# A change to a kernel

A Trainium2 kernel in Tile for eight cores. Each change is traced through the code before it is run; then its result is given, and at the end why.

## The inputs

From the reference program:

~~~python
D_MODEL = 1024
BATCH = 1
SEQ = 1024
DEPTH = 1
CHUNK = 64
D_MIX = D_MODEL
N_MIXERS = 4
GROUP_W = D_MIX // N_MIXERS
POOL_CH = GROUP_W
POOL_WINDOWS = (2, 4, 8, 16)
POOL_GROUPS = len(POOL_WINDOWS)
POOL_GROUP_CH = POOL_CH // POOL_GROUPS
SGU_CH = GROUP_W
SGU_HEADS = 4
SGU_HEAD_CH = SGU_CH // SGU_HEADS
SGU_BLOCK = 128
SCONV_CH = GROUP_W
SCONV_WIDTH = 3
SSD_INNER = GROUP_W
SSD_HEADDIM = 64
SSD_HEADS = SSD_INNER // SSD_HEADDIM
SSD_GROUPS = 2
SSD_STATE = 128
SSD_CONV = 4
SSD_CHUNK = CHUNK
SSD_BC = SSD_GROUPS * SSD_STATE
SSD_CONV_CH = SSD_INNER + 2 * SSD_BC
IN_COLS = POOL_CH + 2 * SGU_CH + 3 * SCONV_CH + 2 * SSD_INNER + 2 * SSD_BC + SSD_HEADS
D_FF = ((8 * D_MODEL + 3 * 256 - 1) // (3 * 256)) * 256
EPS = 1e-6
kernel_name = 'hybrid_parallel_head_group_streaming_encoder'
_first_inputs = setup_float32
_narrow_inputs = setup_float32
~~~

The reference program's inputs, by name, type and shape, before any split over the cores:

~~~text
x: bfloat16 [1, 1024, 1024]
norm_mix_g: bfloat16 [1, 1024]
w_in: bfloat16 [1, 1024, 2564]
pool_w: bfloat16 [1, 4, 64, 64]
pool_b: bfloat16 [1, 256]
pool_scale: bfloat16 [1, 256]
sgu_ln_g: bfloat16 [1, 256]
sgu_ln_b: bfloat16 [1, 256]
sgu_w: bfloat16 [1, 4, 128, 128]
sgu_b: bfloat16 [1, 4, 128]
sconv_w: bfloat16 [1, 3, 256]
ssd_conv_w: bfloat16 [1, 4, 768]
ssd_conv_b: bfloat16 [1, 768]
ssd_dt_bias: bfloat16 [1, 4]
ssd_a_log: bfloat16 [1, 4]
ssd_d: bfloat16 [1, 4]
ssd_norm_g: bfloat16 [1, 256]
w_out: bfloat16 [1, 1024, 1024]
norm_ffn_g: bfloat16 [1, 1024]
w_gate: bfloat16 [1, 1024, 2816]
w_up: bfloat16 [1, 1024, 2816]
w_down: bfloat16 [1, 2816, 1024]
final_norm_g: bfloat16 [1024]
~~~

## The kernel

This version passes the check below.

~~~python
import numpy as np
import ml_dtypes
from concourse import bass, mybir
BF = mybir.dt.bfloat16
F32 = mybir.dt.float32
ACT = mybir.ActivationFunctionType
OP = mybir.AluOpType
AX = mybir.AxisListType
EPS = 1e-6
FF = 352
FT = ((0, 128), (128, 256), (256, 352))
def input_shard_spec():
    mesh = ("core_a", "core_b", "hbm")
    return {
        "w_gate": (None, None, mesh),
        "w_up": (None, None, mesh),
        "w_down": (None, mesh, None),
    }
def _tables():
    band = np.zeros((8, 144, 4, 128), np.float32)
    for p in range(8):
        for g, win in enumerate((2, 4, 8, 16)):
            for l in range(128):
                cnt = min(p * 128 + l + 1, win)
                for j in range(win):
                    t = 16 + l - j
                    if p == 0 and t < 16:
                        continue
                    band[p, t, g, l] += 1.0 / cnt
                band[p, 16 + l, g, l] -= 1.0
    tab = np.zeros((8, 80), np.float32)
    for p in range(8):
        for q in range(8):
            for r in range(8):
                if q < r < p:
                    tab[p, q * 8 + r] = 1.0
            tab[p, 64 + q] = 0.0 if q < p else -1e30
        tab[p, 72] = 1.0 if p > 0 else 0.0
    blk = np.kron(np.eye(16, dtype=np.float32), np.ones((8, 8), np.float32))
    return blk, band.astype(ml_dtypes.bfloat16), tab
def kernel(tc, ins, outs):
    nc = tc.nc
    out = outs[0]
    pe, act, dve, pool, sp = nc.tensor, nc.scalar, nc.vector, nc.gpsimd, nc.sync
    G8 = [list(range(8))]
    blk_np, band_np, tab_np = _tables()
    blk_d = nc.inline_tensor(blk_np, name="blk_tab")
    band_d = nc.inline_tensor(band_np, name="band_tab")
    tab_d = nc.inline_tensor(tab_np, name="core_tab")
    from contextlib import ExitStack
    es = ExitStack()
    with es:
        cst = es.enter_context(tc.sbuf_pool(name="cst", bufs=1))
        wk = es.enter_context(tc.sbuf_pool(name="wk", bufs=1))
        psA = es.enter_context(tc.psum_pool(name="psA", bufs=4))
        psS = es.enter_context(tc.psum_pool(name="psS", bufs=2))
        psH = es.enter_context(tc.psum_pool(name="psH", bufs=2))
        def st(shape, dt, name):
            return wk.tile(shape, dt, name=name)
        def bank(name="bank"):
            return psA.tile([128, 512], F32, name=name, tag="bank")
        def sbank(name="sbank", dt=F32):
            return psS.tile([128, 512 if dt == F32 else 1024], dt, name=name, tag="sbank")
        w_in = ins["w_in"]
        def wcols(name, lo, hi, eng):
            t = cst.tile([128, 8, hi - lo], BF, name=name, tag=name)
            eng.dma_start(out=t[:], in_=w_in[0, :, lo:hi].rearrange("(k p) c -> p k c", p=128))
            return t
        ag = st([128, 8, 132], F32, "ag")
        ag0 = [st([128, 8, 8, 16], BF, f"ag0_{h}") for h in range(2)]
        agc = [None] + [st([128, 8, 8, 32], BF, f"agc{c}") for c in range(1, 4)]
        rec = [st([128, 8, 128], BF, f"rec{m}") for m in range(8)]
        og = st([128, 8, 1024], BF, "og")
        cc = es.enter_context(tc.collective(
            replica_groups=G8, sems=22,
            shared_outs=[t[:] for t in [ag] + ag0 + agc[1:] + rec + [og]]))
        sems = list(cc.sems)
        es.enter_context(tc.manual_schedule())
        def bcast(dst, src, sem, **kw):
            inc = cc.remote_dma_broadcast_einops(dst, src, remote_sem=sem, **kw)
            cc.wait_inc(sem, inc, acquire=[dst])
        def gate(dma, on):
            tc.add_manual_dep(dma.ins, on.ins.name,
                              mybir.DependencyInfo(mybir.DependencyClass.Sync, mybir.DependencyReason.DATA),
                              reason="gate")
        warm = cst.tile([128, 512], BF, name="warm")
        dve.memset(warm[:], 0.0)
        pid = sp.partition_id()
        wS = cst.tile([128, 8, 772], BF, name="wS", tag="wS")
        w_in_r = w_in[0, :, :].rearrange("(k p) c -> p k c", p=128)
        act.dma_start(out=wS[:, 0:4, 512:772], in_=w_in_r[:, 0:4, 2304:2564])
        prmA = cst.tile([32, 128], BF, name="prmA")
        act.dma_start(out=prmA[0:8, :], in_=ins["norm_mix_g"][0, :].rearrange("(k p) -> k p", p=128))
        act.dma_start(out=prmA[8:32, :], in_=ins["ssd_conv_w"][0, :, :].rearrange("t (j p) -> (t j) p", p=128))
        act.preload_act_table_set("natural_log_exp_and_others")
        x_in = ins["x"]
        xo = st([128, 1024], BF, "xo")
        sp.dma_start(out=xo[:], in_=x_in[0, bass.ds(pid * 128, 128), :])
        xh = st([16, 1024], BF, "xh")
        sp.dma_start(out=xh[:], in_=x_in[0, bass.ds(((pid + 7) % 8) * 128 + 112, 16), :])
        tab = cst.tile([128, 80], F32, name="tab")
        sp.dma_start(out=tab[:], in_=tab_d[bass.ds(pid, 1), :].partition_broadcast(128))
        sp.dma_start(out=wS[:, 4:8, 512:772], in_=w_in_r[:, 4:8, 2304:2564])
        sp.dma_start(out=wS[:, :, 256:512], in_=w_in_r[:, :, 2048:2304])
        sp.dma_start(out=wS[:, :, 0:256], in_=w_in_r[:, :, 1792:2048])
        cbrow = cst.tile([128, 768], BF, name="cbrow")
        dve.memset(cbrow[:], 0.0)
        sp.dma_start(out=cbrow[0:1, :], in_=ins["ssd_conv_b"][0:1, :])
        wZ = wcols("wZ", 1536, 1792, sp)
        wP = wcols("wP", 0, 256, sp)
        bando = cst.tile([128, 4, 128], BF, name="bando")
        sp.dma_start(out=bando[:], in_=band_d[bass.ds(pid, 1), 16:144, :, :].rearrange("a t g l -> (a t) g l"))
        bandh = cst.tile([128, 4, 128], BF, name="bandh")
        dve.memset(bandh[:], 0.0)
        sp.dma_start(out=bandh[0:16, :, :], in_=band_d[bass.ds(pid, 1), 0:16, :, :].rearrange("a t g l -> (a t) g l"))
        wV = wcols("wV", 512, 768, sp)
        lng = cst.tile([128, 256], BF, name="lng")
        sp.dma_start(out=lng[:], in_=ins["sgu_ln_g"][0:1, :].partition_broadcast(128))
        lnb = cst.tile([128, 256], BF, name="lnb")
        sp.dma_start(out=lnb[:], in_=ins["sgu_ln_b"][0:1, :].partition_broadcast(128))
        sgw = cst.tile([128, 4, 128], BF, name="sgw")
        sp.dma_start(out=sgw[:], in_=ins["sgu_w"][0, :, :, :].rearrange("h i j -> i h j"))
        sgb = cst.tile([128, 128], BF, name="sgb")
        dve.memset(sgb[:], 0.0)
        sp.dma_start(out=sgb[0:4, :], in_=ins["sgu_b"][0, :, :])
        wU = wcols("wU", 256, 512, sp)
        wC = cst.tile([128, 8, 768], BF, name="wC", tag="wC")
        sp.dma_start(out=wC[:, :, 256:512], in_=w_in_r[:, :, 1024:1280])
        idf = cst.tile([128, 128], F32, name="idf")
        pool.memset(idf[:], 1.0)
        pool.affine_select(idf[:], idf[:], pattern=[[-1, 128]], compare_op=OP.is_equal, fill=0.0, base=0, channel_multiplier=1)
        idb = cst.tile([128, 128], BF, name="idb")
        pool.tensor_copy(idb[:], idf[:])
        tri = cst.tile([128, 128], F32, name="tri")
        pool.memset(tri[:], 1.0)
        pool.affine_select(tri[:], tri[:], pattern=[[1, 128]], compare_op=OP.is_ge, fill=0.0, base=0, channel_multiplier=-1)
        selh = cst.tile([128, 4, 64], BF, name="selh")
        pool.memset(selh[:], 1.0)
        pool.affine_select(selh[:], selh[:], pattern=[[-1, 4], [0, 64]], compare_op=OP.is_equal, fill=0.0, base=0, channel_multiplier=1)
        b4 = cst.tile([128, 12], BF, name="b4")
        pool.dma_start(out=b4[:, 0:4], in_=ins["ssd_dt_bias"][0:1, :].partition_broadcast(128))
        pool.dma_start(out=b4[:, 4:8], in_=ins["ssd_a_log"][0:1, :].partition_broadcast(128))
        pool.dma_start(out=b4[:, 8:12], in_=ins["ssd_d"][0:1, :].partition_broadcast(128))
        ones = cst.tile([128, 128], BF, name="ones")
        dve.memset(ones[:], 1.0)
        mhalf = cst.tile([128, 2], F32, name="mhalf")
        dve.memset(mhalf[:], -0.5)
        epsc = cst.tile([128, 1], F32, name="epsc")
        dve.memset(epsc[:], EPS)
        pw = cst.tile([128, 2, 128], BF, name="pw")
        dve.memset(pw[:], 0.0)
        xp = st([128, 2, 2, 128], BF, "xp")
        dve.memset(xp[:], 0.0)
        xph = st([128, 2, 2, 128], BF, "xph")
        dve.memset(xph[:], 0.0)
        vnb = st([128, 2, 2, 128], BF, "vnb")
        dve.memset(vnb[:], 0.0)
        def warm_pe(n, name):
            w = psH.tile([128, 512], F32, name=name, tag="ph")
            for _ in range(n):
                pe.matmul(w[:], warm[:, 0:128], warm[:], start=True, stop=True)
        warm_pe(5, "warm0")
        ppsA = sbank("ppsA", BF)
        pe.transpose(ppsA[:, 0:32], prmA[:], idb[0:32, 0:32])
        warm_pe(7, "warm1")
        prmT = cst.tile([128, 32], F32, name="prmT")
        dve.tensor_copy(prmT[:], ppsA[:, 0:32])
        dgw = cst.tile([128, 24, 128], BF, name="dgw")
        taps = [t * 6 + j for j in (2, 3, 0, 1, 4, 5) for t in range(4)]
        def diag_dve(i):
            dve.tensor_scalar(dgw[:, i, :], idb[:], prmT[:, 8 + i:9 + i], None, OP.mult)
        def diag_act(i):
            act.activation(dgw[:, i, :], idb[:], ACT.Copy, scale=prmT[:, 8 + i:9 + i])
        for i in taps[0:6]:
            pool.tensor_scalar(dgw[:, i, :], idb[:], prmT[:, 8 + i:9 + i], None, OP.mult)
        prmB = cst.tile([20, 128], BF, name="prmB")
        for r, nm in ((0, "norm_ffn_g"), (14, "pool_b"), (16, "pool_scale"), (18, "ssd_norm_g")):
            n = 8 if r == 0 else 2
            pool.dma_start(out=prmB[r:r + n, :], in_=ins[nm][0, :].rearrange("(k p) -> k p", p=128))
        pool.dma_start(out=prmB[8:14, :], in_=ins["sconv_w"][0, :, :].rearrange("t (j p) -> (t j) p", p=128))
        for g in range(4):
            o = (g % 2) * 64
            pool.dma_start(out=pw[o:o + 64, g // 2, o:o + 64], in_=ins["pool_w"][0, g, :, :])
        sqj = st([128, 1024], BF, "sqj")
        sqk = st([128, 512], BF, "sqk")
        ss = st([128, 2], F32, "ss")
        ssh = st([16, 2], F32, "ssh")
        act.activation(sqj[:, 0:512], xo[:, 0:512], ACT.Square, scale=1.0 / 32.0, accum_out=ss[:, 0:1])
        dve.scalar_tensor_tensor(sqk[:], xo[:, 512:1024], 1.0 / 1024.0, xo[:, 512:1024], OP.mult, OP.mult, accum_out=ss[:, 1:2])
        dve.tensor_scalar(ss[:, 1:2], ss[:, 1:2], EPS, None, OP.add)
        rs = st([128, 1], F32, "rs")
        act.activation(rs[:], ss[:, 0:1], ACT.Ln, bias=ss[:, 1:2])
        act.activation(rs[:], rs[:], ACT.Exp, scale=-0.5)
        act.activation(sqj[0:16, 512:1024], xh[:, 0:512], ACT.Square, scale=1.0 / 32.0, accum_out=ssh[:, 0:1])
        dg = st([128, 128], BF, "dg")
        dve.scalar_tensor_tensor(sqk[0:16, :], xh[:, 512:1024], 1.0 / 1024.0, xh[:, 512:1024], OP.mult, OP.mult, accum_out=ssh[:, 1:2])
        dve.tensor_scalar(ssh[:, 1:2], ssh[:, 1:2], EPS, None, OP.add)
        dve.tensor_scalar(dg[:], idf[:], rs[:, 0:1], None, OP.mult)
        rsh = st([16, 1], F32, "rsh")
        act.activation(rsh[:], ssh[:, 0:1], ACT.Ln, bias=ssh[:, 1:2])
        act.activation(rsh[:], rsh[:], ACT.Exp, scale=-0.5)
        dgh = st([16, 16], BF, "dgh")
        dve.tensor_scalar(dgh[:], idf[0:16, 0:16], rsh[:, 0:1], tab[0:16, 72:73], OP.mult, OP.mult)
        for i in taps[6:8]:
            diag_dve(i)
        hnT = st([128, 8, 144], BF, "hnT")
        pts = []
        for i in range(2):
            pt = bank("pt")
            pts.append(pt)
            for k in range(4):
                pe.matmul(pt[:, k * 128:(k + 1) * 128], xo[:, (i * 4 + k) * 128:(i * 4 + k + 1) * 128], dg[:], start=True, stop=True)
        pth = bank("pth")
        for k in range(8):
            pe.matmul(pth[:, k * 16:(k + 1) * 16], xh[:, k * 128:(k + 1) * 128], dgh[:], start=True, stop=True)
        for k in range(4):
            act.activation(hnT[:, k, 16:144], pts[0][:, k * 128:(k + 1) * 128], ACT.Copy, scale=prmT[:, k:k + 1])
        dve.tensor_tensor(hnT[:, 4:8, 16:144], pts[1][:].rearrange("p (k c) -> p k c", k=4),
                          prmT[:, 4:8].unsqueeze(2).to_broadcast([128, 4, 128]), OP.mult)
        dve.tensor_tensor(hnT[:, :, 0:16], pth[:, 0:128].rearrange("p (k c) -> p k c", k=8),
                          prmT[:, 0:8].unsqueeze(2).to_broadcast([128, 8, 16]), OP.mult)
        for i in taps[8:11]:
            diag_act(i)
        for i in taps[11:14]:
            diag_dve(i)
        warm_pe(2, "warm1b")
        pdt = sbank("pdt")
        for k in range(8):
            pe.matmul(pdt[:, 0:4], hnT[:, k, 16:144], wS[:, k, 768:772], start=(k == 0), stop=(k == 7))
        xbcT = st([128, 6, 144], BF, "xbcT")
        def proj2(j):
            pt = bank("ptp")
            for t in range(2):
                for k in range(8):
                    pe.matmul(pt[:, t * 144:(t + 1) * 144], wS[:, k, (j + t) * 128:(j + t + 1) * 128], hnT[:, k, :],
                              start=(k == 0), stop=(k == 7))
            return pt
        def evac2(eng_copy, j, pt):
            eng_copy(xbcT[:, j:j + 2, :], pt[:, 0:288].rearrange("p (j c) -> p j c", c=144))
        ptC = proj2(4)
        xdt = st([128, 4], F32, "xdt")
        dve.tensor_tensor(xdt[:], pdt[:, 0:4], b4[:, 0:4], OP.add)
        nab = st([128, 4], F32, "nab")
        dve.scalar_tensor_tensor(nab[:], xdt[:], -1.0, xdt[:], OP.mult, OP.min)
        u4 = st([128, 4], F32, "u4")
        act.activation(u4[:], nab[:], ACT.Exp)
        w4 = st([128, 4], F32, "w4")
        dve.tensor_scalar(w4[:], u4[:], 1.0, None, OP.add)
        ln4 = st([128, 4], F32, "ln4")
        act.activation(ln4[:], w4[:], ACT.Ln)
        aex = st([128, 4], F32, "aex")
        act.activation(aex[:], b4[:, 4:8], ACT.Exp)
        act.preload_act_table_set("exp_and_others")
        m4 = st([128, 4], F32, "m4")
        dve.tensor_scalar(m4[:], w4[:], 1.0, None, OP.is_equal)
        d4 = st([128, 4], F32, "d4")
        dve.scalar_tensor_tensor(d4[:], w4[:], -1.0, m4[:], OP.add, OP.add)
        q4 = st([128, 4], F32, "q4")
        dve.reciprocal(d4[:], d4[:])
        dve.tensor_tensor(q4[:], u4[:], d4[:], OP.mult)
        dve.tensor_tensor(ln4[:], ln4[:], m4[:], OP.add)
        r4 = st([128, 4], F32, "r4")
        dve.tensor_tensor(r4[:], ln4[:], q4[:], OP.mult)
        delta = st([128, 4], F32, "delta")
        dve.scalar_tensor_tensor(delta[:], xdt[:], 0.0, r4[:], OP.max, OP.add)
        dA = st([128, 4], F32, "dA")
        dve.scalar_tensor_tensor(dA[:], delta[:], -1.0, aex[:], OP.mult, OP.mult)
        deltaH = st([128, 4], F32, "deltaH")
        dve.tensor_scalar(deltaH[:], delta[:], 0.5, None, OP.mult)
        dH = st([128, 4], F32, "dH")
        dve.tensor_scalar(dH[:], b4[:, 8:12], 0.5, None, OP.mult)
        evac2(act.copy, 4, ptC)
        for i in taps[14:18]:
            diag_act(i)
        for i in taps[18:24]:
            diag_dve(i)
        ptB = proj2(2)
        evac2(dve.tensor_copy, 2, ptB)
        ptX = proj2(0)
        evac2(act.copy, 0, ptX)
        pac = sbank("pac")
        for h in range(4):
            pe.matmul(pac[:, h * 128:(h + 1) * 128], dA[:, h:h + 1].to_broadcast([128, 128]), tri[:], start=True, stop=True)
        pac3 = pac[:].rearrange("p (h l) -> p h l", h=4)
        acd = st([128, 4, 128], F32, "acd")
        acs = st([128, 4], F32, "acs")
        for h in range(4):
            dve.scalar_tensor_tensor(acd[:, h, :], pac3[:, h, :], 1.0, idf[:], OP.mult, OP.mult, accum_out=acs[:, h:h + 1])
        te = st([128, 4], F32, "te")
        dve.tensor_tensor(te[:], pac3[:, :, 127:128].squeeze(2), acs[:], OP.subtract)
        pay = st([128, 132], F32, "pay")
        dve.tensor_copy(pay[:, 128:132], pac3[:, :, 127:128].squeeze(2))
        xbcS = st([128, 6, 128], BF, "xbcS")
        def conv2(j):
            pc = bank("pc")
            for t in range(2):
                s = slice(t * 128, (t + 1) * 128)
                pe.matmul(pc[:, s], cbrow[:, (j + t) * 128:(j + t + 1) * 128], ones[:], start=True, stop=False)
                for k in range(4):
                    pe.matmul(pc[:, s], dgw[:, k * 6 + j + t, :], xbcT[:, j + t, 13 + k:141 + k], start=False, stop=(k == 3))
            return pc
        th = [st([128, 256], F32, f"th{i}") for i in range(3)]
        def silu2(j, pc):
            act.activation(th[j // 2][:], pc[:, 0:256], ACT.Tanh, scale=0.5)
            dve.scalar_tensor_tensor(xbcS[:, j:j + 2, :].rearrange("p j c -> p (j c)"), th[j // 2][:], 1.0, pc[:, 0:256], OP.add, OP.mult)
        pcB = conv2(2)
        pcX = conv2(0)
        ete = st([128, 4], F32, "ete")
        act.activation(ete[:], te[:], ACT.Exp)
        wst = st([128, 4], F32, "wst")
        silu2(2, pcB)
        dve.scalar_tensor_tensor(wst[:], ete[:], 0.25, delta[:], OP.mult, OP.mult)
        silu2(0, pcX)
        eac = st([128, 4], F32, "eac")
        act.activation(eac[:], acs[:], ACT.Exp)
        pz = bank("pz")
        for k in range(8):
            pe.matmul(pz[:, 0:256], hnT[:, k, 16:144], wZ[:, k, :], start=(k == 0), stop=(k == 7))
        ptr = sbank("ptr", BF)
        for j in (2, 3, 0, 1):
            pe.transpose(ptr[:, j * 128:(j + 1) * 128], xbcS[:, j, :], idb[:])
        brow = st([128, 256], BF, "brow")
        act.copy(brow[:], ptr[:, 256:512])
        xrow3 = ptr[:, 0:256].rearrange("p (h c) -> p h c", h=4)
        xw = st([128, 4, 64], BF, "xw")
        dve.tensor_tensor(xw[:], xrow3, wst[:].unsqueeze(2).to_broadcast([128, 4, 64]), OP.mult)
        xdtr = st([128, 4, 64], BF, "xdtr")
        dve.tensor_tensor(xdtr[:], xrow3, deltaH[:].unsqueeze(2).to_broadcast([128, 4, 64]), OP.mult)
        xd = st([128, 4, 64], BF, "xd")
        dve.tensor_tensor(xd[:], xrow3, dH[:].unsqueeze(2).to_broadcast([128, 4, 64]), OP.mult)
        pcC = conv2(4)
        pv = bank("pv")
        for k in range(8):
            pe.matmul(pv[:, 0:256], hnT[:, k, 16:144], wV[:, k, :], start=(k == 0), stop=(k == 7))
        pst = bank("pst")
        for g in range(2):
            pe.matmul(pst[:, g * 128:(g + 1) * 128], brow[:, g * 128:(g + 1) * 128],
                      xw[:, 2 * g:2 * g + 2, :].rearrange("p h c -> p (h c)"), start=True, stop=True)
        pay_i = act.copy(pay[:, 0:128].bitcast(BF), pst[:, 0:256])
        bcast(ag[:], pay[:], sems[0], repeat="R p f -> S p R f")
        sp.dma_start(out=wC[:, :, 512:768], in_=w_in_r[:, :, 1280:1536])
        gate(sp.dma_start(out=wC[:, :, 0:256], in_=w_in_r[:, :, 768:1024]), pay_i)
        wo = cst.tile([128, 8, 1024], BF, name="wo")
        for e in (0, 2, 4, 6):
            sp.dma_start(out=wo[:, e:e + 2, :], in_=ins["w_out"][0, e * 128:(e + 2) * 128, :].rearrange("(k p) c -> p k c", p=128))
        silu2(4, pcC)
        seg = st([128, 4, 128], F32, "seg")
        for h in range(4):
            act.activation(seg[:, h, :], pac3[:, h, :], ACT.Relu, scale=-1.0, bias=acs[:, h:h + 1])
        act.activation(seg[:], seg[:], ACT.Exp, scale=-1.0)
        zt = th[0]
        act.activation(zt[:], pz[:, 0:256], ACT.Tanh, scale=0.5)
        ppsB = sbank("ppsB", BF)
        pe.transpose(ppsB[:, 0:20], prmB[:], idb[0:20, 0:20])
        prmU = cst.tile([128, 20], F32, name="prmU")
        dve.tensor_copy(prmU[:], ppsB[:, 0:20])
        bsc = cst.tile([128, 2], F32, name="bsc")
        dve.tensor_tensor(bsc[:], prmU[:, 14:16], prmU[:, 16:18], OP.mult)
        ph = [psH.tile([128, 512], F32, name=f"ph{i}", tag="ph") for i in range(2)]
        qs = [slice(i * 256, (i + 1) * 256) for i in range(4)]
        for i in range(2):
            pe.matmul(ph[i][:, 0:256], idb[:], xo[:, qs[i]], start=True, stop=False)
        pp1 = bank("pp1")
        for k in range(8):
            pe.matmul(pp1[:, 0:256], hnT[:, k, 16:144], wP[:, k, :], start=(k == 0), stop=(k == 7))
        psc = sbank("psc")
        for g in range(2):
            pe.matmul(psc[:, g * 128:(g + 1) * 128], xbcS[:, 2 + g, :], xbcS[:, 4 + g, :], start=True, stop=True)
        bst = st([128, 6], F32, "bst")
        dve.bn_stats(bst[:], pv[:, 0:256])
        mv = st([128, 2], F32, "mv")
        dve.bn_aggr(mv[:], bst[:])
        rv = st([128, 1], F32, "rv")
        dve.tensor_scalar(rv[:], mv[:, 1:2], EPS, None, OP.add)
        pool.tensor_tensor(rv[:], rv[:], mhalf[:, 0:1], OP.pow)
        dgs = cst.tile([128, 6, 128], BF, name="dgs")
        for i in range(3):
            pool.tensor_scalar(dgs[:, i, :], idb[:], prmU[:, 8 + i:9 + i], None, OP.mult)
        zs = st([128, 256], F32, "zs")
        dve.scalar_tensor_tensor(zs[:], zt[:], 1.0, pz[:, 0:256], OP.add, OP.mult)
        sm = st([128, 2, 128], F32, "sm")
        for g in range(2):
            dve.scalar_tensor_tensor(sm[:, g, :], psc[:, g * 128:(g + 1) * 128], 0.25, tri[:], OP.mult, OP.mult)
        mt = st([128, 4, 128], BF, "mt")
        for g in range(2):
            dve.tensor_tensor(mt[:, 2 * g:2 * g + 2, :], seg[:, 2 * g:2 * g + 2, :],
                              sm[:, g:g + 1, :].to_broadcast([128, 2, 128]), OP.mult)
        eacq = st([128, 4], F32, "eacq")
        dve.tensor_scalar(eacq[:], eac[:], 0.25, None, OP.mult)
        ez = st([128, 4, 64], F32, "ez")
        pool.tensor_tensor(ez[:], zs[:].rearrange("p (h c) -> p h c", h=4),
                           eacq[:].unsqueeze(2).to_broadcast([128, 4, 64]), OP.mult)
        mixT = st([128, 8, 128], BF, "mixT")
        for k in range(8):
            pe.matmul(pp1[0:16, 256:512], hnT[:, k, 0:16], wP[:, k, :], start=(k == 0), stop=(k == 7))
        for o in range(2):
            act.copy(xp[:, :, o, o * 64:o * 64 + 64], pp1[:, 0:256].rearrange("p (t o c) -> p t o c", t=2, o=2)[:, :, o, :])
        for o in range(2):
            act.copy(xph[0:16, :, o, o * 64:o * 64 + 64], pp1[0:16, 256:512].rearrange("p (t o c) -> p t o c", t=2, o=2)[:, :, o, :])
        pwt = sbank("pwt", BF)
        for h in range(4):
            pe.transpose(pwt[:, h * 128:(h + 1) * 128], sgw[:, h, :], idb[:])
        wT = st([128, 4, 128], BF, "wT")
        act.copy(wT[:], pwt[:, 0:512].rearrange("p (h i) -> p h i", h=4))
        pool.memset(wT[64:128, :, 0:64], 0.0)
        pyd = sbank("pyd")
        for h in range(4):
            pe.matmul(pyd[:, h * 64:(h + 1) * 64], idb[:], xd[:, h, :], start=True, stop=False)
            pe.matmul(pyd[:, h * 64:(h + 1) * 64], mt[:, h, :], xdtr[:, h, :], start=False, stop=True)
        pu = bank("pu")
        for t in range(2):
            for k in range(8):
                pe.matmul(pu[:, t * 128:(t + 1) * 128], wU[:, k, t * 128:(t + 1) * 128], hnT[:, k, 16:144], start=(k == 0), stop=(k == 7))
        uT = st([128, 256], BF, "uT")
        act.copy(uT[:], pu[:, 0:256])
        ae = ag[:, :, 128:132]
        dq = st([128, 8, 4, 8], F32, "dq")
        tab3 = tab[:, 0:64].rearrange("p (q r) -> p q r", q=8)
        for h in range(4):
            dve.tensor_tensor(dq[:, :, h, :], tab3, ae[:, :, h].unsqueeze(1).to_broadcast([128, 8, 8]), OP.mult)
        wq = st([128, 8, 4], F32, "wq")
        dve.tensor_reduce(wq[:], dq[:], AX.X, OP.add)
        dve.tensor_tensor(wq[:], wq[:], tab[:, 64:72].unsqueeze(2).to_broadcast([128, 8, 4]), OP.add)
        act.activation(wq[:], wq[:], ACT.Exp)
        act.preload_act_table_set("natural_log_exp_and_others")
        vn = th[2]
        dve.tensor_scalar(vn[:], pv[:, 0:256], mv[:, 0:1], rv[:, 0:1], OP.subtract, OP.mult)
        ydz = st([128, 256], F32, "ydz")
        dve.scalar_tensor_tensor(ydz[:], pyd[:, 0:256], 0.5, zs[:], OP.mult, OP.mult)
        ws = st([128, 7, 4, 64], BF, "ws")
        for q in range(7):
            eng = pool if q in (3, 6) else dve
            eng.tensor_tensor(ws[:, q, :, :], ag[:, q, 0:128].bitcast(BF).rearrange("p (h c) -> p h c", h=4),
                              wq[:, q, :].unsqueeze(2).to_broadcast([128, 4, 64]), OP.mult)
        for i in range(3, 6):
            pool.tensor_scalar(dgs[:, i, :], idb[:], prmU[:, 8 + i:9 + i], None, OP.mult)
        dve.tensor_tensor(vn[:], vn[:], lng[:], OP.mult)
        for o in range(2):
            dve.tensor_tensor(vnb[:, :, o, o * 64:o * 64 + 64], vn[:].rearrange("p (t o c) -> p t o c", t=2, o=2)[:, :, o, :],
                              lnb[:].rearrange("p (t o c) -> p t o c", t=2, o=2)[:, :, o, :], OP.add)
        ppl = bank("ppl")
        for t in range(2):
            dst = ppl[:, t * 128:(t + 1) * 128]
            for o in range(2):
                pe.matmul(dst, xp[:, t, o, :], bando[:, 2 * t + o, :], start=(o == 0), stop=False)
                pe.matmul(dst, xph[:, t, o, :], bandh[:, 2 * t + o, :], start=False, stop=(o == 1))
        plT = st([128, 2, 128], BF, "plT")
        act.copy(plT[:], ppl[:, 0:256].rearrange("p (t l) -> p t l", t=2))
        pcc = bank("pcc")
        for t in range(2):
            for k in range(8):
                pe.matmul(pcc[:, t * 144:(t + 1) * 144], wC[:, k, 256 + t * 128:384 + t * 128], hnT[:, k, :], start=(k == 0), stop=(k == 7))
        ccs = st([128, 288], BF, "ccs")
        act.copy(ccs[:], pcc[:, 0:288])
        pch = bank("pch")
        for t in range(2):
            for k in range(8):
                pe.matmul(pch[:, t * 144:(t + 1) * 144], wC[:, k, 512 + t * 128:640 + t * 128], hnT[:, k, :], start=(k == 0), stop=(k == 7))
        pyo = sbank("pyo")
        for g in range(2):
            for n, q in enumerate((0, 1, 2, 4, 3, 5, 6)):
                pe.matmul(pyo[:, g * 128:(g + 1) * 128], xbcS[:, 4 + g, :],
                          ws[:, q, 2 * g:2 * g + 2, :].rearrange("p h c -> p (h c)"), start=(n == 0), stop=(n == 6))
        pya = bank("pya")
        for t in range(2):
            pe.matmul(pya[:, t * 128:(t + 1) * 128], pw[:, t, :], plT[:, t, :], start=True, stop=True)
        for t in range(2):
            act.activation(mixT[:, t, :], pya[:, t * 128:(t + 1) * 128], ACT.Identity, scale=prmU[:, 16 + t:17 + t], bias=bsc[:, t:t + 1])
        pcb = bank("pcb")
        for t in range(2):
            for k in range(8):
                pe.matmul(pcb[:, t * 128:(t + 1) * 128], wC[:, k, t * 128:(t + 1) * 128], hnT[:, k, 16:144], start=(k == 0), stop=(k == 7))
        pm = bank("pm")
        for t in range(2):
            dst = pm[:, t * 128:(t + 1) * 128]
            pe.matmul(dst, selh[:, 2 * t:2 * t + 2, :].rearrange("p h c -> p (h c)"), sgb[:], start=True, stop=False)
            for o in range(2):
                pe.matmul(dst, vnb[:, t, o, :], wT[:, 2 * t + o, :], start=False, stop=(o == 1))
        tcc = st([128, 2, 144], BF, "tcc")
        dve.tensor_tensor(tcc[:].rearrange("p t c -> p (t c)"), pch[:, 0:288], ccs[:], OP.mult)
        yz = st([128, 256], F32, "yz")
        dve.tensor_tensor(yz[:], pyo[:, 0:256], ez[:].rearrange("p h c -> p (h c)"), OP.mult)
        dve.tensor_tensor(yz[:], yz[:], ydz[:], OP.add)
        yj = th[1]
        ssy = st([128, 2], F32, "ssy")
        act.activation(yj[:, 128:256], yz[:, 128:256], ACT.Square, scale=128.0 ** -0.5, accum_out=ssy[:, 1:2])
        dve.scalar_tensor_tensor(yj[:, 0:128], yz[:, 0:128], 1.0 / 128.0, yz[:, 0:128], OP.mult, OP.mult, accum_out=ssy[:, 0:1])
        rsy = st([128, 2], F32, "rsy")
        act.activation(rsy[:], ssy[:], ACT.Ln, bias=epsc[:])
        act.activation(rsy[:], rsy[:], ACT.Exp, scale=-0.5)
        yn = st([128, 256], BF, "yn")
        dve.tensor_scalar(yn[:, 0:128], yz[:, 0:128], rsy[:, 0:1], None, OP.mult)
        act.activation(yn[:, 128:256], yz[:, 128:256], ACT.Copy, scale=rsy[:, 1:2])
        dve.tensor_tensor(mixT[:, 2:4, :].rearrange("p t l -> p (t l)"), pm[:, 0:256], uT[:], OP.mult)
        pcv = bank("pcv")
        for t in range(2):
            for j in range(3):
                pe.matmul(pcv[:, t * 128:(t + 1) * 128], dgs[:, j * 2 + t, :], tcc[:, t, 14 + j:142 + j], start=(j == 0), stop=(j == 2))
        cbs = st([128, 256], BF, "cbs")
        act.copy(cbs[:], pcb[:, 0:256])
        dve.tensor_tensor(mixT[:, 4:6, :].rearrange("p t l -> p (t l)"), pcv[:, 0:256], cbs[:], OP.mult)
        wgu = cst.tile([128, 2, 8, FF], BF, name="wgu", tag="wS")
        sp.dma_start(out=wgu[:, 0, :, :], in_=ins["w_gate"][0, :, :].rearrange("(k p) c -> p k c", p=128))
        sp.dma_start(out=wgu[:, 1, :, :], in_=ins["w_up"][0, :, :].rearrange("(k p) c -> p k c", p=128))
        ph += [sbank(f"ph{i}") for i in (2, 3)]
        for i in (2, 3):
            pe.matmul(ph[i][:, 0:256], idb[:], xo[:, qs[i]], start=True, stop=False)
        for e in range(6):
            if e == 2:
                pyt = psA.tile([128, 1024], BF, name="pyt", tag="bank")
                for g in range(2):
                    pe.transpose(pyt[:, g * 128:(g + 1) * 128], yn[:, g * 128:(g + 1) * 128], idb[:])
                dve.tensor_scalar(mixT[:, 6, :], pyt[:, 0:128], prmU[:, 18:19], None, OP.mult)
                act.activation(mixT[:, 7, :], pyt[:, 128:256], ACT.Copy, scale=prmU[:, 19:20])
            for i in range(4):
                pe.matmul(ph[i][:, 0:256], mixT[:, e, :], wo[:, e, qs[i]], start=False, stop=False)
        for i in range(4):
            for e in (6, 7):
                pe.matmul(ph[i][:, 0:256], mixT[:, e, :], wo[:, e, qs[i]], start=False, stop=(e == 7))
        hb = st([128, 1024], BF, "hb")
        ss2 = st([128, 4], F32, "ss2")
        for i in (0, 2, 3):
            act.activation(sqj[:, qs[i]], ph[i][:, 0:256], ACT.Square, scale=1.0 / 32.0, accum_out=ss2[:, i:i + 1])
        dve.tensor_copy(hb[:, qs[1]], ph[1][:, 0:256])
        dve.scalar_tensor_tensor(sqk[:, 0:256], hb[:, qs[1]], 1.0 / 1024.0, hb[:, qs[1]], OP.mult, OP.mult, accum_out=ss2[:, 1:2])
        dve.scalar_tensor_tensor(ss2[:, 0:1], ss2[:, 0:1], EPS, ss2[:, 1:2], OP.add, OP.add)
        dve.tensor_tensor(ss2[:, 1:2], ss2[:, 0:1], ss2[:, 2:3], OP.add)
        rs2 = st([128, 1], F32, "rs2")
        act.activation(rs2[:], ss2[:, 3:4], ACT.Ln, bias=ss2[:, 1:2])
        dve.tensor_copy(hb[:, qs[0]], ph[0][:, 0:256])
        act.activation(rs2[:], rs2[:], ACT.Exp, scale=-0.5)
        for i in (2, 3):
            act.copy(hb[:, qs[i]], ph[i][:, 0:256])
        act.preload_act_table_set("silu_and_others")
        dg2 = st([128, 128], BF, "dg2")
        dve.tensor_scalar(dg2[:], idf[:], rs2[:, 0:1], None, OP.mult)
        def warm_pe2(n, name):
            w = bank(name)
            for _ in range(n):
                pe.matmul(w[:], warm[:, 0:128], warm[:], start=True, stop=True)
        warm_pe2(4, "warm2")
        gT = st([128, 4, 8, 32], BF, "gT")
        pt2 = []
        for i in range(2):
            pt = bank("pt2")
            pt2.append(pt)
            for k in range(4):
                kk = i * 4 + k
                pe.matmul(pt[:, k * 128:(k + 1) * 128], hb[:, kk * 128:(kk + 1) * 128], dg2[:], start=True, stop=True)
        warm_pe2(7, "warm3")
        gT0 = st([128, 2, 8, 16], BF, "gT0")
        def g_scale(dst, i, lo, n):
            return dve.tensor_tensor(dst[:, i * 4:i * 4 + 4, :], pt2[i][:].rearrange("p (k r) -> p k r", k=4)[:, :, lo:lo + n],
                                     prmU[:, i * 4:i * 4 + 4].unsqueeze(2).to_broadcast([128, 4, n]), OP.mult)
        for h in range(2):
            for i in range(2):
                gT_i = g_scale(gT0[:, h, :, :], i, h * 16, 16)
        for i in range(2):
            g_scale(gT[:, 1, :, :], i, 32, 32)
        for kk in range(8):
            src = pt2[kk // 4][:, (kk % 4) * 128 + 64:(kk % 4) * 128 + 128].rearrange("p (c r) -> p c r", c=2)
            act.activation(gT[:, 2:4, kk, :], src, ACT.Copy, scale=prmU[:, kk:kk + 1])
        for h in range(2):
            bcast(ag0[h][:], gT0[:, h, :, :], sems[(1, 21)[h]], repeat="R p k r -> S p R k r")
        for c in range(1, 4):
            bcast(agc[c][:], gT[:, c, :, :], sems[1 + c], repeat="R p k r -> S p R k r")
        h1 = st([128, 1024], F32, "h1")
        for i in range(4):
            dve.tensor_copy(h1[:, qs[i]], ph[i][:, 0:256])
        wd = cst.tile([128, 3, 1024], BF, name="wd", tag="wC")
        for t, (lo, hi) in enumerate(FT):
            d = sp.dma_start(out=wd[0:hi - lo, t, :], in_=ins["w_down"][0, lo:hi, :])
            if t == 0:
                gate(d, gT_i)
        blk = cst.tile([128, 128], F32, name="blk")
        sp.dma_start(out=blk[:], in_=blk_d[:, :])
        gS = cst.tile([128, 128], BF, name="gS")
        sp.dma_start(out=gS[:], in_=ins["final_norm_g"][:].rearrange("(j n) -> j n", j=8).unsqueeze(0).to_broadcast([16, 8, 128]))
        res = st([128, 8, 128], F32, "res")
        for m in range(8):
            sp.dma_start(out=res[:, m, :], in_=h1[16 * m:16 * m + 16, :].rearrange("i (j n) -> i j n", j=8))
        ff = es.enter_context(tc.sbuf_pool(name="ff", bufs=3))
        hT = [st([128, 3, 2, 8, 16], BF, f"hT{c}") for c in range(4)]
        out_r = out[0, :, :].rearrange("(r m i) c -> m i r c", r=8, m=8)
        def rows_of(c, k, h=None):
            if c == 0:
                return ag0[h][:, :, k, :]
            if h is None:
                return agc[c][:, :, k, :]
            return agc[c][:, :, k, h * 16:h * 16 + 16]
        def gate_up(c, t):
            lo, hi = FT[t]
            pg = bank("pg")
            if c == 0:
                for h in range(2):
                    for w in range(2):
                        for k in range(8):
                            pe.matmul(pg[:, w * 256 + h * 128:w * 256 + h * 128 + 128], wgu[:, w, k, lo:hi], rows_of(0, k, h),
                                      start=(k == 0), stop=(k == 7))
                pat = "p (h r i) -> p h r i"
                dst = hT[c][:, t, :, :, :]
            else:
                for w in range(2):
                    for k in range(8):
                        pe.matmul(pg[:, w * 256:w * 256 + 256], wgu[:, w, k, lo:hi], rows_of(c, k), start=(k == 0), stop=(k == 7))
                pat = "p (r h i) -> p r h i"
                dst = hT[c][:, t, :, :, :].rearrange("p h r i -> p r h i")
            sg = ff.tile([128, 256], F32, name="sg")
            act.activation(sg[:], pg[:, 0:256], ACT.Silu)
            dve.tensor_tensor(dst, sg[:].rearrange(pat, r=8, h=2), pg[:, 256:512].rearrange(pat, r=8, h=2), OP.mult)
        rc = {}
        def line_up(c):
            rc[c] = cst.tile([128, 8, 256], BF, name=f"rc{c}", tag=("wZ", "wP", "wV", "wU")[c])
            for h in range(2):
                src = ag0[h][:] if c == 0 else agc[c][:, :, :, h * 16:h * 16 + 16]
                dve.tensor_copy(rc[c][:, :, h * 128:h * 128 + 128].rearrange("p k (r i) -> p k r i", r=8),
                                src.rearrange("p r k i -> p k r i"))
        def row_tile(c):
            pr = bank("prow")
            pr4 = pr[:, 0:384].rearrange("p (h w n) -> p h w n", h=2, w=2)
            for h in range(2):
                for k in range(8):
                    pe.matmul(pr4[:, h, :, :], rc[c][:, k, h * 128:h * 128 + 128], wgu[:, :, k, 256:352], start=(k == 0), stop=(k == 7))
            sg = ff.tile([128, 2, 96], F32, name="sgr", bufs=2)
            act.activation(sg[:], pr4[:, :, 0, :], ACT.Silu)
            hr = ff.tile([128, 2, 96], BF, name="hr", bufs=2)
            dve.tensor_tensor(hr[:], sg[:], pr4[:, :, 1, :], OP.mult)
            return hr
        def gate_up_half(t, h):
            lo, hi = FT[t]
            pg = bank("pg")
            for w in range(2):
                for k in range(8):
                    pe.matmul(pg[:, w * 128:w * 128 + 128], wgu[:, w, k, lo:hi], rows_of(3, k, h), start=(k == 0), stop=(k == 7))
            sg = ff.tile([128, 256], F32, name="sg")[:, 0:128]
            act.activation(sg, pg[:, 0:128], ACT.Silu)
            return lambda: dve.tensor_tensor(hT[3][:, t, h, :, :].rearrange("p r i -> p (r i)"), sg, pg[:, 128:256], OP.mult)
        def row_tile_half(h):
            pr = bank("prow")
            for k in range(8):
                pe.matmul(pr[:, 0:192], rc[3][:, k, h * 128:h * 128 + 128], wgu[:, :, k, 256:352], start=(k == 0), stop=(k == 7))
            sg = ff.tile([128, 2, 96], F32, name="sgr", bufs=2)[:, 0, :]
            act.activation(sg, pr[:, 0:96], ACT.Silu)
            hr = ff.tile([128, 2, 96], BF, name="hr", bufs=2)[:, 0, :]
            return hr, lambda: dve.tensor_tensor(hr, sg, pr[:, 96:192], OP.mult)
        def row_turn_half(h, hr):
            pt = psA.tile([128, 1024], BF, name="prt", tag="bank")
            pe.transpose(pt[0:96, 0:128], hr, idb[:])
            act.copy(hT[3][0:96, 2, h, :, :].rearrange("p r i -> p (r i)"), pt[0:96, 0:128])
        def row_turn(c, hr):
            pt = psA.tile([128, 1024], BF, name="prt", tag="bank")
            for h in range(2):
                pe.transpose(pt[0:96, h * 128:(h + 1) * 128], hr[:, h, :], idb[:])
            act.copy(hT[c][0:96, 2, :, :, :].rearrange("p h r i -> p (h r i)"), pt[0:96, 0:256])
        def down(m, dve_piece=None):
            c, half = m // 2, m % 2
            if half == 0:
                pd = [psH.tile([128, 512], F32, name=f"pd{i}", tag="ph") for i in range(2)]
            else:
                pd = [sbank(f"pd{i}") for i in range(2)]
            pieces = [(pd[0], 0, 512), (pd[1], 512, 1024)]
            if m == 7:
                pieces = [(pd[0], 0, 512), (pd[1], 512, 768), (bank("pd2"), 768, 1024)]
            part = ff.tile([128, 1024], BF, name="part", bufs=3)
            if m == 7:
                order = [(i, t) for t in (0, 2) for i in range(3)] + [(i, 1) for i in range(3)]
            elif m == 6:
                order = [(0, 0), (0, 2), (1, 0), (1, 2), (0, 1), (1, 1)]
            else:
                order = [(0, 0), (0, 1), (1, 0), (1, 1), (0, 2), (1, 2)]
            seen = {}
            for i, t in order:
                lo, hi = FT[t]
                n = hi - lo
                ps, c0, c1 = pieces[i]
                seen[i] = seen.get(i, 0) + 1
                pe.matmul(ps[:, 0:c1 - c0], hT[c][0:n, t, half, :, :].rearrange("p r i -> p (r i)"),
                          wd[0:n, t, c0:c1], start=(seen[i] == 1), stop=(seen[i] == 3))
            for i, (ps, c0, c1) in enumerate(pieces):
                (dve.tensor_copy if dve_piece == i else act.copy)(part[:, c0:c1], ps[:, 0:c1 - c0])
            bcast(rec[m][:], part[:], sems[5 + m], rearrange="R (S i) (j n) -> S (i j) R n", sizes={"j": 8})
        h2 = [st([128, 128], F32, f"h2_{m}") for m in range(6)] + [None] * 2
        ss3 = [st([128, 2], F32, f"ss3_{p}") for p in range(2)]
        ss_of = {m: ss3[m // 2][:, m % 2:m % 2 + 1] for m in range(4)}
        for m in range(4, 8):
            ss_of[m] = st([128, 1], F32, f"ss_{m}")[:]
        def reduce_a(m):
            dve.tensor_reduce(h2[m][:], rec[m][:].rearrange("p r n -> p n r"), AX.X, OP.add)
        def reduce_dve(m):
            reduce_a(m)
            reduce_b(m)
        def reduce_b(m):
            dve.tensor_tensor(h2[m][:], h2[m][:], res[:, m, :], OP.add)
            square(m)
        def reduce_start(ms):
            prs = [bank("pr") for _ in ms]
            for m, pr in zip(ms, prs):
                pe.matmul(pr[:, 0:128], idf[:], res[:, m, :], start=True, stop=False)
                h2[m] = pr[:, 0:128]
        def reduce_rec(m):
            for r in range(8):
                pe.matmul(h2[m], idb[:], rec[m][:, r, :], start=False, stop=(r == 7))
            act.activation(sqj[:, 0:128], h2[m], ACT.Square, scale=1.0 / 32.0, accum_out=ss_of[m])
        def square(m):
            sq = ff.tile([128, 128], F32, name="sq")
            dve.scalar_tensor_tensor(sq[:], h2[m][:], 1.0 / 1024.0, h2[m][:], OP.mult, OP.mult, accum_out=ss_of[m])
        def send(m, rs3, store_now=True):
            o = ff.tile([128, 128], BF, name="o", bufs=4)
            dve.scalar_tensor_tensor(o[:], h2[m][:], rs3, gS[:], OP.mult, OP.mult)
            bcast(og[16 * m:16 * m + 16, :, :], o[:], sems[13 + m], repeat="R (i j) n -> S i R (j n)", sizes={"j": 8})
            if store_now:
                store(m)
        def store(m):
            return sp.dma_start(out=out_r[m], in_=og[16 * m:16 * m + 16, :, :])
        def sum_rows(pss, ss_ap):
            pe.matmul(pss[:, 0:ss_ap.shape[1]], blk[:], ss_ap, start=True, stop=True)
            return pss
        def final_pool(pss, n):
            rs3 = ff.tile([128, 2], F32, name="rs3")
            dve.tensor_scalar(rs3[:, 0:n], pss[:, 0:n], EPS, None, OP.add)
            pool.tensor_tensor(rs3[:, 0:n], rs3[:, 0:n], mhalf[:, 0:n], OP.pow)
            return rs3
        def final_act(pss):
            rs3 = ff.tile([128, 1], F32, name="rs3a")
            act.activation(rs3[:], pss[:, 0:1], ACT.Ln, bias=epsc[:])
            act.activation(rs3[:], rs3[:], ACT.Exp, scale=-0.5)
            return rs3
        gate_up(0, 0)
        line_up(0)
        gate_up(0, 1)
        hr = row_tile(0)
        gate_up(1, 0)
        line_up(1)
        row_turn(0, hr)
        down(0, 1)
        line_up(2)
        gate_up(1, 1)
        line_up(3)
        down(1, 1)
        hr = row_tile(1)
        reduce_dve(0)
        gate_up(2, 0)
        row_turn(1, hr)
        reduce_dve(1)
        down(2)
        gate_up(2, 1)
        pss0 = sum_rows(bank("pss"), ss3[0][:])
        r0 = final_pool(pss0, 2)
        reduce_dve(2)
        down(3)
        send(0, r0[:, 0:1])
        send(1, r0[:, 1:2])
        hr = row_tile(2)
        reduce_dve(3)
        mul = gate_up_half(0, 0)
        mul()
        row_turn(2, hr)
        down(4)
        hr, mul = row_tile_half(0)
        pss1 = sum_rows(bank("pss"), ss3[1][:])
        r1 = final_pool(pss1, 2)
        mul()
        send(2, r1[:, 0:1])
        send(3, r1[:, 1:2])
        down(5)
        mul = gate_up_half(1, 0)
        reduce_dve(4)
        row_turn_half(0, hr)
        mul()
        hr, mul = row_tile_half(1)
        pss4 = sum_rows(bank("pss"), ss_of[4])
        rp4 = final_pool(pss4, 1)
        mul()
        reduce_a(5)
        send(4, rp4[:, 0:1])
        reduce_b(5)
        down(6)
        mul = gate_up_half(0, 1)
        mul()
        row_turn_half(1, hr)
        pss5 = sum_rows(bank("pss"), ss_of[5])
        rp5 = final_pool(pss5, 1)
        mul = gate_up_half(1, 1)
        send(5, rp5[:, 0:1])
        mul()
        down(7, 0)
        reduce_start((7, 6))
        reduce_rec(6)
        act.preload_act_table_set("natural_log_exp_and_others")
        pss6 = sum_rows(psH.tile([128, 512], F32, name="pss6", tag="ph"), ss_of[6])
        rp6 = final_pool(pss6, 1)
        send(6, rp6[:, 0:1])
        reduce_rec(7)
        pss7 = sum_rows(psH.tile([128, 512], F32, name="pss7", tag="ph"), ss_of[7])
        r7 = final_act(pss7)
        send(7, r7[:, 0:1])
~~~

## The check

Each version is built for the chip and then run in the instruction-level simulator with its race detector on. The run must end, and the outputs must be finite and agree with the reference within bounds. A version can fail by a data race, a semaphore race, a deadlock, NaN or inf, wrong values, a read of memory that it has not written, or a refusal by the build. The simulator fills memory that was never written with NaN and refuses most reads of bytes that still belong to an earlier tile. Tile gives a tile its slot at its first write; tiles of one tag take their slots in the order in which the code first writes them, while other ready work may be reordered; a deadlock over slots is found when the kernel is built.

## Change 1, to the kernel above

~~~diff
--- before.py
+++ after.py
@@ -36,7 +36,7 @@
                     tab[p, q * 8 + r] = 1.0
             tab[p, 64 + q] = 0.0 if q < p else -1e30
         tab[p, 72] = 1.0 if p > 0 else 0.0
-    blk = np.kron(np.eye(16, dtype=np.float32), np.ones((8, 8), np.float32))
+    blk = np.kron(np.ones((8, 8), np.float32), np.eye(16, dtype=np.float32))
     return blk, band.astype(ml_dtypes.bfloat16), tab
 def kernel(tc, ins, outs):
     nc = tc.nc
@@ -575,10 +575,10 @@
         blk = cst.tile([128, 128], F32, name="blk")
         sp.dma_start(out=blk[:], in_=blk_d[:, :])
         gS = cst.tile([128, 128], BF, name="gS")
-        sp.dma_start(out=gS[:], in_=ins["final_norm_g"][:].rearrange("(j n) -> j n", j=8).unsqueeze(0).to_broadcast([16, 8, 128]))
+        sp.dma_start(out=gS[:], in_=ins["final_norm_g"][:].rearrange("(j n) -> j n", j=8).unsqueeze(1).to_broadcast([8, 16, 128]))
         res = st([128, 8, 128], F32, "res")
         for m in range(8):
-            sp.dma_start(out=res[:, m, :], in_=h1[16 * m:16 * m + 16, :].rearrange("i (j n) -> i j n", j=8))
+            sp.dma_start(out=res[:, m, :], in_=h1[16 * m:16 * m + 16, :].rearrange("i (j n) -> j i n", j=8))
         ff = es.enter_context(tc.sbuf_pool(name="ff", bufs=3))
         hT = [st([128, 3, 2, 8, 16], BF, f"hT{c}") for c in range(4)]
         out_r = out[0, :, :].rearrange("(r m i) c -> m i r c", r=8, m=8)
@@ -652,7 +652,7 @@
             for h in range(2):
                 pe.transpose(pt[0:96, h * 128:(h + 1) * 128], hr[:, h, :], idb[:])
             act.copy(hT[c][0:96, 2, :, :, :].rearrange("p h r i -> p (h r i)"), pt[0:96, 0:256])
-        def down(m, dve_piece=None):
+        def down(m, dve_pieces=()):
             c, half = m // 2, m % 2
             if half == 0:
                 pd = [psH.tile([128, 512], F32, name=f"pd{i}", tag="ph") for i in range(2)]
@@ -660,10 +660,10 @@
                 pd = [sbank(f"pd{i}") for i in range(2)]
             pieces = [(pd[0], 0, 512), (pd[1], 512, 1024)]
             if m == 7:
-                pieces = [(pd[0], 0, 512), (pd[1], 512, 768), (bank("pd2"), 768, 1024)]
+                pieces = [(pd[0], 0, 256), (bank("pd3"), 256, 512), (pd[1], 512, 768), (bank("pd2"), 768, 1024)]
             part = ff.tile([128, 1024], BF, name="part", bufs=3)
             if m == 7:
-                order = [(i, t) for t in (0, 2) for i in range(3)] + [(i, 1) for i in range(3)]
+                order = [(i, t) for t in (0, 2) for i in range(4)] + [(i, 1) for i in range(4)]
             elif m == 6:
                 order = [(0, 0), (0, 2), (1, 0), (1, 2), (0, 1), (1, 1)]
             else:
@@ -677,12 +677,22 @@
                 pe.matmul(ps[:, 0:c1 - c0], hT[c][0:n, t, half, :, :].rearrange("p r i -> p (r i)"),
                           wd[0:n, t, c0:c1], start=(seen[i] == 1), stop=(seen[i] == 3))
             for i, (ps, c0, c1) in enumerate(pieces):
-                (dve.tensor_copy if dve_piece == i else act.copy)(part[:, c0:c1], ps[:, 0:c1 - c0])
-            bcast(rec[m][:], part[:], sems[5 + m], rearrange="R (S i) (j n) -> S (i j) R n", sizes={"j": 8})
+                (dve.tensor_copy if i in dve_pieces else act.copy)(part[:, c0:c1], ps[:, 0:c1 - c0])
+            pat = "R (S i) (j n) -> S (j i) R n"
+            if m < 7:
+                bcast(rec[m][:], part[:], sems[5 + m], rearrange=pat, sizes={"j": 8})
+            else:
+                inc = 0
+                for b in range(2):
+                    inc += cc.remote_dma_broadcast_einops(rec[m][64 * b:64 * b + 64, :, :], part[:, 512 * b:512 * b + 512],
+                                                          remote_sem=sems[5 + m], rearrange=pat, sizes={"j": 4})
+                cc.wait_inc(sems[5 + m], inc, acquire=[rec[m][:]])
         h2 = [st([128, 128], F32, f"h2_{m}") for m in range(6)] + [None] * 2
         ss3 = [st([128, 2], F32, f"ss3_{p}") for p in range(2)]
         ss_of = {m: ss3[m // 2][:, m % 2:m % 2 + 1] for m in range(4)}
-        for m in range(4, 8):
+        ss45 = st([128, 2], F32, "ss45")
+        ss_of[4], ss_of[5] = ss45[:, 0:1], ss45[:, 1:2]
+        for m in (6, 7):
             ss_of[m] = st([128, 1], F32, f"ss_{m}")[:]
         def reduce_a(m):
             dve.tensor_reduce(h2[m][:], rec[m][:].rearrange("p r n -> p n r"), AX.X, OP.add)
@@ -707,7 +717,7 @@
         def send(m, rs3, store_now=True):
             o = ff.tile([128, 128], BF, name="o", bufs=4)
             dve.scalar_tensor_tensor(o[:], h2[m][:], rs3, gS[:], OP.mult, OP.mult)
-            bcast(og[16 * m:16 * m + 16, :, :], o[:], sems[13 + m], repeat="R (i j) n -> S i R (j n)", sizes={"j": 8})
+            bcast(og[16 * m:16 * m + 16, :, :], o[:], sems[13 + m], repeat="R (j i) n -> S i R (j n)", sizes={"j": 8})
             if store_now:
                 store(m)
         def store(m):
@@ -732,11 +742,11 @@
         gate_up(1, 0)
         line_up(1)
         row_turn(0, hr)
-        down(0, 1)
+        down(0, (1,))
         line_up(2)
         gate_up(1, 1)
         line_up(3)
-        down(1, 1)
+        down(1, (1,))
         hr = row_tile(1)
         reduce_dve(0)
         gate_up(2, 0)
@@ -768,28 +778,25 @@
         row_turn_half(0, hr)
         mul()
         hr, mul = row_tile_half(1)
-        pss4 = sum_rows(bank("pss"), ss_of[4])
-        rp4 = final_pool(pss4, 1)
         mul()
-        reduce_a(5)
-        send(4, rp4[:, 0:1])
-        reduce_b(5)
+        reduce_dve(5)
         down(6)
         mul = gate_up_half(0, 1)
         mul()
         row_turn_half(1, hr)
-        pss5 = sum_rows(bank("pss"), ss_of[5])
-        rp5 = final_pool(pss5, 1)
+        pss2 = sum_rows(bank("pss"), ss45[:])
+        r2 = final_pool(pss2, 2)
         mul = gate_up_half(1, 1)
-        send(5, rp5[:, 0:1])
+        act.preload_act_table_set("natural_log_exp_and_others")
+        send(4, r2[:, 0:1])
+        send(5, r2[:, 1:2])
         mul()
-        down(7, 0)
+        down(7, (1, 3))
         reduce_start((7, 6))
         reduce_rec(6)
-        act.preload_act_table_set("natural_log_exp_and_others")
         pss6 = sum_rows(psH.tile([128, 512], F32, name="pss6", tag="ph"), ss_of[6])
-        rp6 = final_pool(pss6, 1)
-        send(6, rp6[:, 0:1])
+        r6 = final_act(pss6)
+        send(6, r6[:, 0:1])
         reduce_rec(7)
         pss7 = sum_rows(psH.tile([128, 512], F32, name="pss7", tag="ph"), ss_of[7])
         r7 = final_act(pss7)
~~~

### Trace

**Step 1. The hunks.**
- `_tables`: `blk` becomes `kron(ones 8x8, eye 16)`, still [128,128] F32.
- `gS` source becomes [8,16,128]. The eight `res` loads take `h1` as "j i n".
- `down` takes a tuple `dve_pieces`. For m=7 it has four 256-column pieces, with a new `bank("pd3")` in tag "bank". The order is over four pieces.
- `down` broadcast pattern becomes `S (j i) R n`. For m=7 there are two broadcasts on `sems[12]` and one wait.
- `ss45` [128,2] replaces two [128,1] tiles.
- `send` takes `R (j i) n`.
- Calls: tuple arguments for `down(0)` and `down(1)`. The sums for 4 and 5 are merged and both sends moved after `gate_up_half(1, 1)`. `preload_act_table_set` moves up. `final_act` serves m=6.

**Step 2. Is the new partition order the same in every user?**
Old partition: i*8+j. New partition: j*16+i, with j in 0..7 and i in 0..15.
- `rec[m]`, from `(j i)`: partition 16 (j=1, i=0) holds row 0, columns 128..255.
- `res[:, m, :]` from [8,16,128] flattened: partition 16 is also j=1, i=0.
- `gS`: `unsqueeze(1)` gives [8,1,128], broadcast to [8,16,128]; partition 16 holds g columns 128..255.
- `blk`: entry (j*16+i, j'*16+i') is 1 exactly when i=i'. Partition 16 sums 0, 16, ..., 112, which are the eight column groups of row 0.
- `send`: `(j i)` to row i, columns (j n), returns partition 16 to row 0, columns 128..255.
All five uses match; no reader is left in the old order.

**Step 3. Can the `res` DMA be addressed this way?**
`h1[16*m:16*m+16, :].rearrange("i (j n) -> j i n", j=8)` has steps [128,8], [1024,16], [1,128] in F32 elements. The partition step is in dim 1. The old form had i in dim 0.
The Trainium skill's DMA page says that an SBUF-side pattern whose later dim steps partitions builds and runs but mis-addresses on the chip, and that neuron-cc rejects the plain transposed form. Read so, i=1 would address past the 4096-byte row of `h1`.
The other loop order does not avoid it: with i leading, the destination steps 16 partitions in dim 1. A single descriptor pattern cannot lead with the partition on both sides.
Read flat, element j*128 + i*1024 + n of the slice is h1[16m+i, 128j+n], the intended value. The printed lines do not show whether the simulator uses flat indexing or whether the builder splits or refuses the pattern. This stays an open risk of refusal or wrong values.

**Step 4. The same question for the broadcasts.**
`part` to `rec`: for destination S the source is partitions 16S..16S+15. For `(j i)` the destination is contiguous, but the source order j, i, n puts the partition second. `send` has the mirror case: the source is 128 partitions, and `og` takes i after j. The einops helper chooses the DMAs; its body is left out. The risk is the one in step 3, with the possibility of a split per j.

**Step 5. Do the two halves for m=7 fit?**
b=0: `part[:, 0:512]`, j=4, n=128, destination `rec[7][0:64]`; 4*16=64 partitions. b=1: columns 512..1023, destination 64..127, where j=4 starts at 4*16=64. The shapes are [64,8,128] on both trips.
The wait uses the sum of both increments. The skill's warning about two DMAs on one semaphore is about a wait for an intermediate value. Here the whole total is awaited before `acquire=[rec[m][:]]`, and no other transfer uses `sems[12]`. A partial arrival from both halves cannot satisfy the total.

**Step 6. PSUM in `down(7)`.**
half=1, so `pd[0]`, `pd[1]` come from psS. Tag "bank" first writes, in order: pg(0,1), prt, pss2, pg(1,1), pd3, pd2, pr7, pr6. With four slots, pd3 needs pg(0,1) freed, whose `mul()` is earlier. pd2 needs prt freed by `act.copy` in `row_turn_half(1, hr)`. pr7 needs pss2, read by a DVE add before send(4). pr6 needs pg(1,1), whose `mul()` is before `down(7)`. No slot waits on a later instruction.
The order for m=7 is (0..3,0), (0..3,2), (0..3,1). Each piece gets three matmuls with start on the first and stop on the third, in four separate banks, so no start clears another group's bits. The 256-column copies cover `part` 0..1023 completely; pieces 0 and 2 go to ACT, 1 and 3 to DVE. The race question closes on separate banks.

**Step 7. `ss45` and the moved sends.**
`reduce_dve(4)` writes column 0 through `square`'s `accum_out`; `reduce_dve(5)` writes column 1. Both precede `sum_rows(bank("pss"), ss45[:])`, whose width is 2, and `final_pool(pss2, 2)` uses `mhalf[:, 0:2]`. No unwritten column is read.
Could the engines wait in a circle? send(4) on DVE waits for Pool's pow, which waits for an earlier DVE add, which waits for PE's `blk` matmul, which waits for earlier DVE squares. All of these precede it. Across cores, `reduce_dve(5)` needs every core's `down(5)`, which each core issues before it; `rec[7]` similarly follows `down(7)` everywhere. No circle forms.
The removed pss4 and pss5 had no other readers.

**Step 8. Activation tables and the tail.**
`gate_up_half(1, 1)` issues the last Silu before the moved preload. After it ACT runs Copy, Square, Ln and Exp; the early kernel used Square, Ln and Exp under the same set. `final_act(pss6)` reads column 0 and `epsc`, and its `rs3a` tag has three slots for two uses. `reduce_rec(7)` follows on ACT without feeding it. Scaling stays consistent: Square with 1/32 and the `blk` sum give the mean over 1024.

**Step 9. Names and space.**
`dve_piece` has no remaining use: the calls pass `(1,)`, `(1, 3)` or nothing. `rp4`, `rp5`, `rp6` are gone with their readers. `ss45` holds 8 bytes of data per partition, the same as the two tiles it replaces.

**Step 10. Weighing.**
The arithmetic, semaphores, slots and engine order close. What remains is the partition in dim 1 of the `res` loads and of the einops transfers. A refusal by the build would be met first; wrong values would follow if the simulator keeps the chip's row rule. With flat addressing the values are right, as step 3 shows. The riskiest new access otherwise is the pair of m=7 broadcasts, closed by `cc.wait_inc(sems[5 + m], inc, acquire=[rec[m][:]])`. The forecast is a pass, held down by the unresolved addressing question.

Verdict before the run: it passes the check (chance of passing: 62 in 100).

### Result

The version was refused by the build.

~~~text
ValueError: I-878: neuron-cc cannot compile the DMA traced at kernel.py:645. Its source access pattern on h1_864 is [[128, 8], [1024, 16], [1, 128]] ([step, count] in elements, after Bass reshaped it to match the other side), starting at element 0. Dim 0 has a step of 128, but dim 0 on SB visits partitions, which are 1024 elements apart in this tensor. To stay inside one partition, make that partition dim 0 with a count of 1 and put the steps in later dims, for example tile[p : p + 1, :].rearrange("o (a b) -> o a b", b=...). To visit several partitions, step a multiple of 1024 elements, or issue one DMA for each step of dim 0.
~~~

## Trying a fix

Step 3 found it: in the `res` loads, "j i n" makes `[128, 8]` dim 0 of `h1`, whose partitions lie 1024 elements apart. One DMA per j mends this; the `down` and `send` broadcasts of step 4 likely repeat the slip and are split likewise.

~~~diff
--- before.py
+++ after.py
@@ -579,5 +579,6 @@
         res = st([128, 8, 128], F32, "res")
         for m in range(8):
-            sp.dma_start(out=res[:, m, :], in_=h1[16 * m:16 * m + 16, :].rearrange("i (j n) -> j i n", j=8))
+            for j in range(8):
+                sp.dma_start(out=res[16 * j:16 * j + 16, m, :], in_=h1[16 * m:16 * m + 16, 128 * j:128 * j + 128])
         ff = es.enter_context(tc.sbuf_pool(name="ff", bufs=3))
         hT = [st([128, 3, 2, 8, 16], BF, f"hT{c}") for c in range(4)]
@@ -679,13 +680,9 @@
             for i, (ps, c0, c1) in enumerate(pieces):
                 (dve.tensor_copy if i in dve_pieces else act.copy)(part[:, c0:c1], ps[:, 0:c1 - c0])
-            pat = "R (S i) (j n) -> S (j i) R n"
-            if m < 7:
-                bcast(rec[m][:], part[:], sems[5 + m], rearrange=pat, sizes={"j": 8})
-            else:
-                inc = 0
-                for b in range(2):
-                    inc += cc.remote_dma_broadcast_einops(rec[m][64 * b:64 * b + 64, :, :], part[:, 512 * b:512 * b + 512],
-                                                          remote_sem=sems[5 + m], rearrange=pat, sizes={"j": 4})
-                cc.wait_inc(sems[5 + m], inc, acquire=[rec[m][:]])
+            inc = 0
+            for j in range(8):
+                inc += cc.remote_dma_broadcast_einops(rec[m][16 * j:16 * j + 16, :, :], part[:, 128 * j:128 * j + 128],
+                                                      remote_sem=sems[5 + m], rearrange="R (S i) n -> S i R n")
+            cc.wait_inc(sems[5 + m], inc, acquire=[rec[m][:]])
         h2 = [st([128, 128], F32, f"h2_{m}") for m in range(6)] + [None] * 2
         ss3 = [st([128, 2], F32, f"ss3_{p}") for p in range(2)]
@@ -718,5 +715,9 @@
             o = ff.tile([128, 128], BF, name="o", bufs=4)
             dve.scalar_tensor_tensor(o[:], h2[m][:], rs3, gS[:], OP.mult, OP.mult)
-            bcast(og[16 * m:16 * m + 16, :, :], o[:], sems[13 + m], repeat="R (j i) n -> S i R (j n)", sizes={"j": 8})
+            inc = 0
+            for j in range(8):
+                inc += cc.remote_dma_broadcast_einops(og[16 * m:16 * m + 16, :, 128 * j:128 * j + 128], o[16 * j:16 * j + 16, :],
+                                                      remote_sem=sems[13 + m], repeat="R i n -> S i R n")
+            cc.wait_inc(sems[13 + m], inc, acquire=[og[16 * m:16 * m + 16, :, :]])
             if store_now:
                 store(m)
~~~

Each transfer now walks 16 partitions in dim 0 and one 128-column group, so the refused source shape is gone, and partition 16*j+i keeps its meaning in every user. The new risk is count: 64 `res` loads and eight broadcasts per `down` and per `send`, summed before one wait. The helper may limit outstanding sends or dislike slices of a shared buffer. A second fault after the refusal is possible, so the forecast is a moderate pass. Chance of passing: 64 in 100.

The patched version passed the check.

The run confirms that eight one-column-group loads per m cure the refusal while the j-major order stays; the patched version was not run on a chip. It does not show that the broadcasts needed splitting: the message names only the `h1` source, and the body of the einops helper is left out. They were a guess, and they replace the two-half send for m=7 by eight one-group sends.

## Why change 1 failed

The deciding rule is printed in the message: a source dim 0 on SBUF with a count above 1 must step whole partitions. The DMA page of the Trainium skill points the same way, since the DGE takes the partition from dim 0 only. Before the change, "i j n" put the row step first, and the j groups were steps inside a row, so the load was legal.

On a chip. The build refuses this version, so no program exists and nothing reaches a chip.

The trace in hindsight. Step 3 had the fault in hand and did not follow it to the end. It wrote out the pattern, stated that "The partition step is in dim 1", and cited the rejection of the plain transposed form. It then set flat indexing against these and left "an open risk". Its claim that a single pattern cannot lead with the partition on both sides holds, but it did not ask what follows when the loads are left as one pattern each.

Step 10 says a refusal "would be met first" and still forecasts a pass. Step 4 put the einops broadcasts under the same risk; the message speaks of the `h1` load alone, and the patched version rewrites both broadcasts, so it leaves that risk undecided. The index match of step 2 and the slot order of step 6 hold on a recount. Step 1 is loose in saying that both sends moved after `gate_up_half(1, 1)`: before the change `send(5, rp5[:, 0:1])` already stood after it, and only the send for 4 moved past it. The refusal does not turn on this.

To carry over. When a rearrange on the SBUF side of a plain DMA changes the order of dimensions, compare the step of dim 0 with the tile's elements per partition. If it is not a multiple of that row and the count is above 1, forecast a build refusal rather than an open risk.
